# Two-layer transformer with feed-forward, windowed attention, matrix-memory and convolution branches

A Trainium2 kernel in raw Bass, and a series of changes to it. Each change is traced through the code, then its result is given.

Each of the two layers runs a feed-forward block, a mixer of attention, matrix memory and convolution, and a second feed-forward block over 512 tokens. The load queue `sp` streams weight slabs into two `raw` slots; the scalar engine copies each slab into a rounded high part `wh`, and the vector engine subtracts to get the low part `wl`. The tensor engine sums three products of high and low parts in PSUM, using the four `main` banks for projections and the four banks of `side` for transposes, attention and partial sums. Buffers are placed by hand and share addresses across phases. Counted semaphores, wrapped in `Signal`, order every hand-over between the engines and the DMA queue.

## The inputs

The reference program's inputs, by name, type and shape:

~~~text
x: float32 [1, 512, 1024]
positions: int32 [1, 512]
w_in: float32 [2, 1024, 7432]
b_in: float32 [2, 7432]
attn_sinks: float32 [2, 8]
mlstm_norm_w: float32 [2, 512]
conv_w: float32 [2, 3, 512]
w_branch: float32 [2, 3, 512, 1024]
w_out: float32 [2, 1024, 1024]
ffn1_w_gu: float32 [2, 1024, 5632]
ffn1_w_down: float32 [2, 2816, 1024]
ffn2_w_gu: float32 [2, 1024, 5632]
ffn2_w_down: float32 [2, 2816, 1024]
ln_w: float32 [2, 3, 1024]
ln_b: float32 [2, 3, 1024]
~~~

## The kernel

This version passes the check below. Parts that the changes do not touch are left out, as marked.

~~~python
from contextlib import ExitStack
import concourse.bass as bass
import numpy as np
from concourse import mybir
F32 = mybir.dt.float32
F32R = mybir.dt.float32r
I32 = mybir.dt.int32
ALU = mybir.AluOpType
ACT = mybir.ActivationFunctionType
AX = mybir.AxisListType
P = 128
SEQ, D, DEPTH = 512, 1024, 2
KD = D // P
DFF = 2816
KF = DFF // P
NB = SEQ // P
HD = 64
NQ, NKV = 8, 2
MH = 4
ROT = HD // 4
THETA = 500000.0
WB = 512
KB = WB // P
EPS = 1e-5
ALPHA = (2.0 * DEPTH) ** 0.25
NEG = -1e30
P_IN = 7432
TWO_PI = 2.0 * np.pi
C_AQ, C_AK, C_AV, C_MQ = 0, 512, 640, 768
C_MO, C_IF, C_CX = 2304, 2816, 2824
C_GATE = C_CX + 3 * WB
B_Q, B_K, B_MQ, B_MK, B_MO, B_CX, B_CC, B_CB, B_G = 0, 4, 6, 10, 18, 22, 26, 30, 34
PAR_NW = 58
PAR_CONV = PAR_NW + 4
PAR_SINK = PAR_CONV + 12
NPAR = PAR_SINK + 8
K_ID, K_ONE, K_MASK, K_PREV, K_OWNT, K_PREVT, K_MT, K_FREQ = 0, 128, 256, 384, 512, 640, 768, 896
K_HALF_PI = 897
K_EPS = K_HALF_PI + 1
NCONST = K_EPS + 1
S_FFN = KF + 12
S_MIX = 40
S_LAYER = 2 * S_FFN + S_MIX
HALF = D // 2
N_VG = P + 8 + 256
N_ROWS = P + 8 + WB
GROUPS_FFN = ((0, 4), (4, 4), (8, 4), (12, 4), (16, 4), (20, 2)), ((0, 2), (2, 4), (6, 4), (10, 4), (14, 4), (18, 4))
GROUPS_OUT = ((0, 4), (4, 4)), ((0, 4), (4, 4))
NORMS = 3 * DEPTH
BRANCH_ORDER = (2, 0, 1)
def build(nc, xT, x_in, positions, w_in, w_branch, w_out, gu1, down1, gu2, down2, ln_w, ln_b, par_in, const_in, bias_in, out):
    ctx = ExitStack()
    with ctx:
        base = (nc.sbuf_base + 127) // 128 * 128
        top = [base]
        def at(name, shape, dt, offset):
            return nc.alloc_sbuf_tensor_at(name, shape, dt, offset=offset)
        def place(name, shape, dt=F32):
            size = int(np.prod(shape[1:])) * 4
            t = at(name, shape, dt, top[0])
            top[0] += (size + 31) // 32 * 32
            return t
# ... lines 63 to 73 left out
        hl = place("hl", [P, KF, SEQ], F32R)
        def big(name, kb, shape, dt=F32):
            return at(name, shape, dt, big_at + int(kb * KB1))
        q = big("q", 0, [P, 4, SEQ])
# ... lines 78 to 100 left out
        yMl = big("yMl", 52.25, [P, 4, SEQ], F32R)
        mh = [big(f"mh{i}", (12, 20)[i], [P, 4, SEQ], F32R) for i in range(2)]
        ml = [big(f"ml{i}", (28, 60.25)[i], [P, 4, SEQ], F32R) for i in range(2)]
        CS = big("CS", 8, [P, 3, P + 1])
        ytmp = big("ytmp", 10, [P, SEQ])
        x0 = big("x0", 72, [P, KD, 256])
        sx = [at(f"sx{i}", [P, 4, P], F32, x_at + 2 * KB1 * i) for i in range(2)]
        pT = at("pT", [P, 2, SEQ], F32, x_at + 8 * KB1)
        const = place("const", [P, NCONST])
        cosT = place("cosT", [P, SEQ])
        sinT = place("sinT", [P, SEQ])
        par_all = place("par_all", [P, DEPTH, NPAR])
        kbias = place("kbias", [P, MH])
        cols = place("cols", [P, 5, 16])
# ... lines 115 to 133 left out
        t_at = top[0]
        def tmp(name, kb, shape, dt=F32):
            assert t_at + int(kb * KB1) + int(np.prod(shape[1:])) * 4 <= nc.sbuf_usable_end
            return at(name, shape, dt, t_at + int(kb * KB1))
# ... lines 138 to 153 left out
        own_turned, prev_turned = const[:, K_OWNT:K_OWNT + P], const[:, K_PREVT:K_PREVT + P]
        pm = [ctx.enter_context(nc.psum_tensor(f"main{i}", [P, SEQ], F32)) for i in range(4)]
        sd = ctx.enter_context(nc.psum_tensor("side", [P, 4, SEQ], F32))
        both_scores = sd[:, 0:2, :].rearrange("p b (j k) -> p (b j) k", j=2)
        prev_scores, own_scores = both_scores[:, :, 0:P], both_scores[:, :, P:2 * P]
        grows = nc.dram_tensor("grows", (DEPTH, 16, P), F32, kind="Internal").ap()
        spill = nc.dram_tensor("spill", (SEQ, D), F32, kind="Internal").ap()
        class Signal:
            def __init__(self, name, per_layer=0):
                self.sem = ctx.enter_context(nc.semaphore(name))
                self.name, self.per = name, per_layer
            def val(self, layer, count):
                assert layer * self.per + count > 0, self.name
                return layer * self.per + count
        class Order:
            def __init__(self, eng, own):
                self.eng, self.own = eng, own
                self.n, self.last = {}, None
            def up(self, sig=None):
                sig = sig or self.own
                self.n[sig] = self.n.get(sig, 0) + 1
                self.last = sig
                return sig.sem, 1
            def settle(self):
                self.eng.wait_ge(self.last.sem, self.n[self.last])
# ... lines 179 to 182 left out
        bias_in_ = Signal("bias_in_")
        const_in_ = Signal("const_in_")
        par_in_ = Signal("par_in_")
        w0_in = [Signal(f"w0_in{i}") for i in range(4)]
        w1_in = Signal("w1_in")
        x0_in = [Signal(f"x0_in{i}") for i in range(4)]
        begin_hi = Signal("begin_hi")
        begin_lo = Signal("begin_lo")
        xt_in = [Signal(f"xt_in{t}") for t in range(NB)]
        pos_in = Signal("pos_in")
        rows_in_ = Signal("rows_in_")
        spill_out = Signal("spill_out")
        x_back = [Signal(f"x_back{t}") for t in range(NB)]
# ... lines 196 to 275 left out
        def f32(a):
            return a.bitcast(F32)
        def slab_shape(g):
            n = g % S_LAYER
            if n >= S_FFN + S_MIX:
                n -= S_FFN + S_MIX
            if n < KF:
                return 8, 256
            if n < S_FFN:
                return (2 if n - KF in (5, 6) else 4), 512
            s = n - S_FFN
            if s < 2:
                return 4, N_VG
            if s == 4:
                return 8, 128
            if s >= 36 or (s >= 18 and (s - 18) % 3 == 2):
                return 4, 512
            return 8, 256
        def loads_of(g):
            return {S_FFN: 3, S_FFN + 1: 3, S_FFN + 2: 2, S_FFN + 3: 2}.get(g % S_LAYER, 1)
        arrived, so_far = [], [0, 0]
        for g_ in range(DEPTH * S_LAYER):
            so_far[g_ % 2] += 16 * loads_of(g_) if g_ else 0
            arrived.append(so_far[g_ % 2])
        def turn(v, t, b):
            return 8 * v - 4 + 2 * t + b + 1
        def half(n, h):
            k, c = slab_shape(n)
            return (0, k // 2 * c) if h == 0 else (k // 2 * c, k * c)
        def apart(eng):
            eng.sem_inc(passed.sem, 1)
        def pieces(n, h):
# ... lines 308 to 310 left out
            def read(j):
                return lambda t: t[:, a:b].rearrange("p (k b j c) -> p k j b c", b=2, j=2, c=HD)[:, :, j]
            def write(j):
                return lambda t: t[:, a:b].rearrange("p (k j b c) -> p k j b c", j=2, b=2, c=HD)[:, :, j]
# ... lines 315 to 317 left out
        def _(sp):
# ... lines 319 to 342 left out
            def tiles(w, layer):
                return w[layer].rearrange("(k p) n -> p k n", p=P)
            def gate_up(g, gu, layer, j, i):
                load(g, tiles(gu, layer)[:, :, i * 256 + j * DFF:i * 256 + j * DFF + 256])
            def rows(layer, j):
                for dst, src in ((lnw, ln_w), (lnb, ln_b)):
                    sp.dma_start(dst[:, :], src[layer, j].partition_broadcast(P)).then_inc(rows_in_.sem, 16)
            def token_tile(src, t):
                return src[P * t:P * t + P, :]
            def ffn(layer, f, gu, down, begun=0):
                n0 = layer * S_LAYER + f * (S_FFN + S_MIX)
                wd = tiles(down, layer)
                for i in range(KF // 2):
                    for j in range(2):
                        if 2 * i + j >= begun:
                            gate_up(n0 + 2 * i + j, gu, layer, j, i)
                j = 0
                for p, groups in enumerate(GROUPS_FFN):
                    for k0, kk in groups:
                        load(n0 + KF + j, wd[:, k0:k0 + kk, HALF * p:HALF * p + HALF])
                        j += 1
                        if j == 4:
                            sp.wait_ge(hid_l.sem, hid_l.val(layer, 22 * f + 22))
                            rows(layer, 2 * f)
                            if layer == 0 and f == 0:
                                sp.dma_start(positions_in[:, :], positions[0, :].partition_broadcast(P)).then_inc(pos_in.sem, 16)
                                for t in range(2):
                                    sp.dma_start(xt[:, t, :], token_tile(x_in, t)).then_inc(xt_in[t].sem, 16)
            first = tiles(gu1, 0)
            xT_k = xT.rearrange("(k p) t -> p k t", p=P)
            for i in range(4):
                sp.dma_start(raw[0][:, 512 * i:512 * i + 512].rearrange("p (k c) -> p k c", c=256),
                             first[:, 2 * i:2 * i + 2, 0:256]).then_inc(w0_in[i].sem, 16)
                sp.dma_start(x0[:, 2 * i:2 * i + 2, :], xT_k[:, 2 * i:2 * i + 2, 0:256]).then_inc(x0_in[i].sem, 16)
            for k0, kk, landed in ((0, 2, w1_in), (2, 2, raw_in[1][0]), (4, 4, raw_in[1][1])):
                sp.dma_start(raw[1][:, 256 * k0:256 * (k0 + kk)].rearrange("p (k c) -> p k c", c=256),
                             first[:, k0:k0 + kk, DFF:DFF + 256]).then_inc(landed.sem, 16)
            sp.dma_start(const[:, :], const_in).then_inc(const_in_.sem, 16)
            for t in (2, 3):
                sp.dma_start(xt[:, t, :], token_tile(x_in, t)).then_inc(xt_in[t].sem, 16)
            sp.dma_start(par_all[:, :, :], par_in.rearrange("l p n -> p l n")).then_inc(par_in_.sem, 16)
            for layer in range(DEPTH):
                ffn(layer, 0, gu1, down1, begun=2 if layer == 0 else 0)
                n1 = layer * S_LAYER + S_FFN
                wi, wo = tiles(w_in, layer), tiles(w_out, layer)
                for s in range(2):
# ... lines 389 to 391 left out
                for s in range(2, S_MIX):
# ... lines 393 to 416 left out
                    if s == 3:
                        for t in range(NB):
                            sp.wait_ge(z_ready.sem, NB * 3 * layer + t + 1)
                            sp.dma_start(token_tile(spill, t), xt[:, t, :]).then_inc(spill_out.sem, 16)
                    if s == 9:
                        sp.wait_ge(g_rows.sem, g_rows.val(layer, 1))
# ... lines 423 to 431 left out
                    if s == 32:
                        sp.wait_ge(m2_ps.sem, m2_ps.val(layer, MH))
                        rows(layer, 1)
                sp.wait_ge(mg_lo.sem, mg_lo.val(layer, KD))
                for t in range(NB):
                    sp.dma_start(xt[:, t, :], token_tile(spill, t)).then_inc(x_back[t].sem, 16)
                ffn(layer, 1, gu2, down2)
            for t in range(NB - 1):
                sp.wait_ge(z_ready.sem, NB * (NORMS - 1) + t + 1)
                sp.dma_start(token_tile(out, t), xt[:, t, :]).then_inc(out_done.sem, 16)
            for p in range(2):
                sp.wait_ge(z_ready.sem, NB * NORMS + p)
                sp.dma_start(token_tile(out, NB - 1)[:, HALF * p:HALF * p + HALF],
                             xt[:, NB - 1, HALF * p:HALF * p + HALF]).then_inc(out_done.sem, 16)
            sp.wait_ge(out_done.sem, 16 * (NB + 1))
        @block.scalar
        def _(act):
            o = Order(act, own_act)
            def split_half(g, h):
                slot = g % 2
                if h == 0 and g >= 2:
                    act.wait_ge(slab_done.sem, g - 1)
                act.wait_ge(raw_in[slot][h].sem, arrived[g])
                for get, put in pieces(g, h):
                    ins = act.activation(put(wh[slot]), get(raw[slot]), ACT.Copy)
                ins.then_inc(*o.up(w_hi))
            def split(g):
                for h in range(2):
                    split_half(g, h)
            def high(v, t):
                for b in range(2):
                    act.wait_ge(turned.sem, turn(v, t, b))
                    act.activation(xh[:, 4 * b:4 * b + 4, P * t:P * t + P],
                                   sd[:, 2 * (t % 2) + b, :].rearrange("p (c t) -> p c t", c=4),
                                   ACT.Copy).then_inc(*o.up(xhi_ready))
            def start():
                for i in range(4):
                    some, c = slice(512 * i, 512 * i + 512), slice(2 * i, 2 * i + 2)
                    act.wait_ge(w0_in[i].sem, 16)
                    act.activation(wh[0][:, some], raw[0][:, some], ACT.Copy).then_inc(*o.up(w_hi if i % 2 else begin_hi))
                    act.wait_ge(x0_in[i].sem, 16)
                    act.activation(xh[:, c, 0:256], x0[:, c, :], ACT.Copy).then_inc(*o.up(xhi_ready))
                act.wait_ge(w1_in.sem, 16)
                act.activation(wh[1][:, 0:512], raw[1][:, 0:512], ACT.Copy).then_inc(*o.up(begin_hi))
                act.wait_ge(raw_in[1][0].sem, 16)
                act.activation(wh[1][:, 512:1024], raw[1][:, 512:1024], ACT.Copy).then_inc(*o.up(w_hi))
                split_half(1, 1)
                high(0, 2)
                high(0, 3)
            def root(L, t):
                act.wait_ge(var_ready.sem, NB * L + t + 1)
                act.activation(lsd[:, t:t + 1], lag[:, t, 1:2], ACT.Sqrt,
                               bias=const[:, K_EPS:K_EPS + 1]).then_inc(*o.up(root_ready))
            def norm_tail(L, g):
                split(g)
# ... lines 487 to 499 left out
            def ffn(layer, f):
                n0 = layer * S_LAYER + f * (S_FFN + S_MIX)
                for i in range(KF // 2):
                    split(n0 + 2 * i + 2)
                    act.wait_ge(slab_done.sem, n0 + 2 * i + 1)
                    if n0 + i:
                        act.wait_ge(hid_f.sem, hid_f.val(layer, 22 * f + 2 * i))
                    for m in range(2):
                        act.activation(sil[m][:, :], pm[m][:, :], ACT.Silu).then_inc(*o.up(silu_ready))
                    for m in range(2):
                        act.wait_ge(hid_f.sem, hid_f.val(layer, 22 * f + 2 * i + m + 1))
                        act.activation(hh[:, 2 * i + m, :], hp[m][:, :], ACT.Copy).then_inc(*o.up(hid_h))
                    split(n0 + 2 * i + 3)
                if f == 0:
                    act.wait_ge(kb_ready.sem, kb_ready.val(layer, 1))
                for j in range(1, 10):
                    split(n0 + KF + j + 1)
                    if layer == 0 and f == 0 and j == 6:
                        act.wait_ge(angles_ready.sem, 1)
                        act.activation(turns[:, :], angle[:, :], ACT.Abs).then_inc(*o.up())
                        o.settle()
                        act.activation(sinT[:, :], angle[:, :], ACT.Sin)
                        act.activation(cosT[:, :], turns[:, :], ACT.Sin, bias=const[:, K_HALF_PI:K_HALF_PI + 1],
                                       scale=-1.0).then_inc(*o.up(table_ready))
                act.activation(lut[:, :], ident[:, 0:1], ACT.Sqrt)
                norm_tail(3 * layer + 2 * f, n0 + S_FFN - 1)
# ... lines 526 to 567 left out
                for j in range(4):
                    act.activation(b[:, j, :], own_scores[:, j, :], ACT.Exp, bias=nmx[:, j:j + 1], scale=float(HD) ** -0.5,
                                   accum_out=sums[:, j:j + 1])
                act.activation(es[:, :], es[:, :], ACT.Exp).then_inc(*o.up(sc_exp))
            def attn_out(layer, u):
                blk, jj = divmod(u, 2)
                act.wait_ge(o_ps.sem, o_ps.val(layer, u + 1))
                act.activation(yA[:, :, P * blk:P * blk + P].rearrange("p (g j) t -> p g j t", g=2)[:, :, jj],
                               sd[:, 3, 0:256].rearrange("p (a t) -> p a t", a=2), ACT.Copy).then_inc(*o.up(o_used))
            def mem1(layer, h):
                act.wait_ge(dm_ready.sem, dm_ready.val(layer, h + 1))
                for n in range(NB):
                    c = 4 * n + h
                    ins = act.activation(Dm[:, n, :], Dm[:, n, :], ACT.Exp, bias=cols[:, 0, c:c + 1])
                ins.then_inc(*o.up(dexp))
            def mem2(layer, h):
                act.wait_ge(m2_ps.sem, m2_ps.val(layer, h + 1))
                act.activation(numh[:, 0:3, :], sd[:, 1, 0:3 * P + 3].rearrange("p (n t) -> p n t", n=3)[:, :, 0:P], ACT.Copy)
                act.activation(numh[:, 3, :], sd[:, 3, 0:P], ACT.Copy).then_inc(*o.up(numl_ready))
            def mem3(layer, h):
                act.wait_ge(mvar.sem, mvar.val(layer, h + 1))
                act.activation(rst[:, :], rst[:, :], ACT.Sqrt).then_inc(*o.up(mstd))
            def mem4(layer, h):
                act.wait_ge(ym_ready.sem, ym_ready.val(layer, h + 1))
                act.activation(yMh[:, h, :], ytmp[:, :], ACT.Copy).then_inc(*o.up(ym_hi))
            def mixer(layer):
                n1 = layer * S_LAYER + S_FFN
                for s in range(S_MIX - 2):
                    if s:
                        split(n1 + s + 1)
                    if 8 <= s < 16:
                        attn_out(layer, s - 8)
                    if s >= 18 and s < 30:
                        h, r = divmod(s - 18, 3)
                        if r == 1:
                            mem3(layer, h)
                        if r == 2:
# ... lines 605 to 612 left out
                    elif s < 36:
# ... lines 614 to 622 left out
                        elif t >= 4:
                            for m in range(4):
                                k = 4 * (t - 4) + m
                                act.wait_ge(merged.sem, merged.val(layer, k + 1))
                                act.activation(mh[k // 4][:, k % 4, :], x[:, k, :], ACT.Copy).then_inc(*o.up(mg_hi))
                    if s == 5:
                        for i in range(4):
                            act.wait_ge(roped.sem, roped.val(layer, i + 1))
                            act.activation(qh[:, i, :], q[:, i, :], ACT.Copy).then_inc(*o.up(qk_hi))
                        memory_gates(layer, s)
                        act.wait_ge(roped.sem, roped.val(layer, 5))
                        act.activation(kh[:, :], kT[:, :], ACT.Copy).then_inc(*o.up(qk_hi))
                    if 6 <= s < 14:
                        attn_exp(layer, s - 6)
                    if s in (15, 16):
                        for c in (2 * (s - 15), 2 * (s - 15) + 1):
                            act.wait_ge(yc_f.sem, yc_f.val(layer, c + 1))
                            act.activation(yCh[:, c, :], convtmp[:, :], ACT.Copy).then_inc(*o.up(yc_hi))
                    if s == 23:
                        act.wait_ge(slab_done.sem, n1 + s + 1)
                        for c in range(4):
                            act.activation(yAh[:, c, :], yA[:, c, :], ACT.Copy).then_inc(*o.up(ya_hi))
                    if s >= 18 and s < 30 and (s - 18) % 3 == 0:
                        mem2(layer, (s - 18) // 3)
# ... lines 647 to 654 left out
        def _(pool):
            o = Order(pool, own_pool)
            G = nc.gpsimd
            def angles():
                an, tu, part = angle[:, :], turns[:, :], cosT[:, :]
                def then(ins, sig=None):
                    ins.then_inc(*o.up(sig))
                    o.settle()
                    apart(pool)
                pool.wait_ge(const_in_.sem, 16)
                pool.wait_ge(pos_in.sem, 16)
                then(G.tensor_copy(part, positions_in[:, :]))
# ... lines 667 to 678 left out
        def _(dve):
            o = Order(dve, own_dve)
            V = nc.vector
            def split_half(g, h):
                slot = g % 2
                dve.wait_ge(w_hi.sem, 2 * g + h + 1)
                for get, put in pieces(g, h):
                    ins = V.tensor_tensor(put(wl[slot]), get(raw[slot]), f32(put(wh[slot])), ALU.subtract)
                ins.then_inc(*o.up(w_lo))
            def split(g):
                for h in range(2):
                    split_half(g, h)
            def low(v, t):
                for b in range(2):
                    dve.wait_ge(xhi_ready.sem, 8 * v + 2 * t + b + 1)
                    some = (slice(None), slice(4 * b, 4 * b + 4), slice(P * t, P * t + P))
                    V.tensor_tensor(xl[some], sd[:, 2 * (t % 2) + b, :].rearrange("p (c t) -> p c t", c=4), f32(xh[some]),
                                    ALU.subtract).then_inc(*o.up(x_ready))
            def start():
                for i in range(4):
                    some, c = slice(512 * i, 512 * i + 512), slice(2 * i, 2 * i + 2)
                    dve.wait_ge((w_hi if i % 2 else begin_hi).sem, i // 2 + 1)
                    V.tensor_tensor(wl[0][:, some], raw[0][:, some], f32(wh[0][:, some]),
                                    ALU.subtract).then_inc(*o.up(w_lo if i % 2 else begin_lo))
                    dve.wait_ge(xhi_ready.sem, i + 1)
                    V.tensor_tensor(xl[:, c, 0:256], x0[:, c, :], f32(xh[:, c, 0:256]),
                                    ALU.subtract).then_inc(*o.up(x_ready))
                for i in range(2):
                    some = slice(512 * i, 512 * i + 512)
                    dve.wait_ge((w_hi if i else begin_hi).sem, 3)
                    V.tensor_tensor(wl[1][:, some], raw[1][:, some], f32(wh[1][:, some]),
                                    ALU.subtract).then_inc(*o.up(w_lo if i else begin_lo))
                split_half(1, 1)
                low(0, 2)
                low(0, 3)
            def part_of(L, p, t, done, ps):
                if t < NB - 1:
                    dve.wait_ge(part_done.sem, 6 * L + 3 * p + t + 1)
                else:
                    dve.wait_ge(slab_done.sem, done)
                some = xt[:, t, HALF * p:HALF * p + HALF]
                V.scalar_tensor_tensor(out=some, in0=some, scalar=ALPHA, in1=ps, op0=ALU.mult,
                                       op1=ALU.add).then_inc(*o.up(acc_free if p and t == NB - 1 else None))
                o.settle()
                V.bn_stats(lst[:, t, p, :], some).then_inc(*o.up())
            def first_part(L, t, done):
                if L % 3 == 1:
                    dve.wait_ge(x_back[t].sem, 16 * (L // 3 + 1))
                elif L == 0:
                    dve.wait_ge(xt_in[t].sem, 16)
                part_of(L, 0, t, done, sd[:, t, :])
            def stats(L, t, done):
# ... lines 731 to 734 left out
            def scale(L, t):
                o.settle()
                V.scalar_tensor_tensor(out=xt[:, t, :], in0=xt[:, t, :], scalar=lag[:, t, 0:1], in1=lnw[:, :],
                                       op0=ALU.subtract, op1=ALU.mult).then_inc(*o.up())
            def finish(L, t):
                dve.wait_ge(root_ready.sem, NB * L + t + 1)
# ... lines 741 to 743 left out
                for c in (slice(0, HALF), slice(HALF, D)) if last else (slice(0, D),):
                    V.scalar_tensor_tensor(out=xt[:, t, c], in0=xt[:, t, c], scalar=lri[:, t:t + 1], in1=lnb[:, c],
                                           op0=ALU.mult, op1=ALU.add).then_inc(*o.up(z_ready))
            def norm_tail(L, g, left=()):
                split(g)
# ... lines 749 to 772 left out
            def ffn(layer, f):
                n0 = layer * S_LAYER + f * (S_FFN + S_MIX)
                L = 3 * layer + 2 * f
                for i in range(KF // 2):
                    split(n0 + 2 * i + 2)
                    dve.wait_ge(slab_done.sem, n0 + 2 * i + 2)
                    for m in range(2):
                        dve.wait_ge(silu_ready.sem, silu_ready.val(layer, 22 * f + 2 * i + m + 1))
                        V.scalar_tensor_tensor(out=hp[m][:, :], in0=pm[2 + m][:, :], scalar=0.5, in1=sil[m][:, :],
                                               op0=ALU.mult, op1=ALU.mult).then_inc(*o.up(hid_f))
                    for m in range(2):
                        dve.wait_ge(hid_h.sem, hid_h.val(layer, 22 * f + 2 * i + m + 1))
                        c = 2 * i + m
                        V.tensor_tensor(hl[:, c, :], hp[m][:, :], f32(hh[:, c, :]), ALU.subtract).then_inc(*o.up(hid_l))
                    split(n0 + 2 * i + 3)
                if f == 0:
                    dve.wait_ge(par_in_.sem, 16)
                    V.tensor_scalar(kbias[:, :], par_all[:, layer, B_MK:B_MK + 4], float(P) ** -0.5, None,
                                    ALU.mult).then_inc(*o.up(kb_ready))
                for j in range(1, 10):
                    split(n0 + KF + j + 1)
                    if j == 6:
                        for t in range(NB):
                            first_part(L, t, n0 + KF + 6)
                norm_tail(L, n0 + S_FFN - 1)
# ... lines 798 to 807 left out
            def heads(a):
                return a.rearrange("p (h c) -> p h c", h=2)
# ... lines 810 to 830 left out
            def memory_gates(layer, s):
                if s == 2:
# ... lines 833 to 835 left out
                    V.scalar_tensor_tensor(out=gf, in0=gf, scalar=0.0, in1=gs[:, :],
                                           op0=ALU.min, op1=ALU.subtract).then_inc(*o.up(gates_tok))
                if s == 3:
                    dve.wait_ge(rows_ps.sem, rows_ps.val(layer, 1))
# ... lines 840 to 844 left out
                    o.settle()
                    V.tensor_tensor(ra[:, :], ri[:, :], rb[:, :], ALU.subtract).then_inc(*o.up())
                    o.settle()
                    V.tensor_tensor_scan(rloc[:, :], ra[:, :], ra[:, :], -3e38, ALU.max, ALU.max).then_inc(*o.up(scans))
                if s == 4:
# ... lines 850 to 852 left out
                    for n in range(NB):
# ... lines 854 to 857 left out
                        if n < NB - 1:
                            V.tensor_tensor(mrow[0:1, 36 + 4 * n:40 + 4 * n], b, g, ALU.add).then_inc(*o.up())
                    V.tensor_tensor(mrow[0:1, 64:80], mrow[0:1, 32:48], mrow[0:1, 48:64], ALU.subtract).then_inc(*o.up(decay_row))
                if s == 5:
                    dve.wait_ge(carry_ps.sem, carry_ps.val(layer, 1))
# ... lines 863 to 871 left out
            def four(a):
                return a.unsqueeze(1).broadcast_to([P, 4, P])
# ... lines 874 to 895 left out
                V.reciprocal(mx[:, :], sums[:, :]).then_inc(*o.up())
                o.settle()
                V.tensor_tensor(b[:, :, :], b[:, :, :], mx[:, :].unsqueeze(2).broadcast_to([P, 4, P]),
                                ALU.mult).then_inc(*o.up(p_ready))
            def attn_pT(layer, u):
                def turned_p(w):
                    return pT[:, w, :].rearrange("p (j t) -> p j t", j=4)
                dve.wait_ge(pT_ps.sem, pT_ps.val(layer, u + 1))
                if u < 2:
                    V.tensor_copy(pT[:, 1, :], sd[:, 2, :]).then_inc(*o.up(pT_dve))
                else:
                    V.tensor_tensor(turned_p(0), n4(sd[:, 2, :]), four(prev_turned), ALU.mult)
                    V.tensor_tensor(turned_p(1), n4(sd[:, 2, :]), four(own_turned), ALU.mult).then_inc(*o.up(pT_dve))
            def of_head(kind, h):
                return cols[:, kind, :].rearrange("p (n h) -> p n h", h=4)[:, :, h]
            def n4(a):
                return a.rearrange("p (n t) -> p n t", n=NB)
            def n3(a):
                return a[:, 0:3 * P + 3].rearrange("p (n t) -> p n t", n=3)
            def mem1(layer, h):
                dve.wait_ge(gb_in.sem, gb_in.val(layer, 16 * h + 16))
                mt = const[:, K_MT:K_MT + P].unsqueeze(1).broadcast_to([P, NB, P])
                V.scalar_tensor_tensor(out=Dm[:, :, :], in0=gb[:, :, :], scalar=-1.0, in1=mt,
                                       op0=ALU.mult, op1=ALU.add).then_inc(*o.up(dm_ready))
                dve.wait_ge(m1_ps.sem, m1_ps.val(layer, h + 1))
                V.tensor_tensor(kw[:, :, :], n4(sd[:, 2, :]), of_head(3, h).unsqueeze(2).broadcast_to([P, NB, P]),
                                ALU.mult).then_inc(*o.up())
                dve.wait_ge(dexp.sem, dexp.val(layer, h + 1))
                V.tensor_tensor(Dm[:, :, :], Dm[:, :, :], n4(sd[:, 0, :]), ALU.mult).then_inc(*o.up(s_ready))
# ... lines 925 to 1013 left out
            def mixer(layer):
                n1 = layer * S_LAYER + S_FFN
                L = 3 * layer + 1
                for s in range(S_MIX - 2):
# ... lines 1018 to 1037 left out
                    if s == 5:
# ... lines 1039 to 1046 left out
                        dve.wait_ge(qk_hi.sem, qk_hi.val(layer, 5))
                        V.tensor_tensor(kl[:, :], kT[:, :], f32(kh[:, :]), ALU.subtract).then_inc(*o.up(qk_lo))
                    if 7 <= s < 15:
                        attn_pT(layer, s - 7)
# ... lines 1051 to 1070 left out
                    if s == 23:
                        for c in range(4):
                            dve.wait_ge(ya_hi.sem, ya_hi.val(layer, c + 1))
                            V.tensor_tensor(yAl[:, c, :], yA[:, c, :], f32(yAh[:, c, :]), ALU.subtract).then_inc(*o.up(ya_lo))
                for t in range(NB - 1):
                    first_part(L, t, None)
# ... lines 1077 to 1083 left out
        def _(pe):
            T = nc.tensor
            def weights(g):
                kk, cw = slab_shape(g)
                return (w[g % 2][:, 0:kk * cw].rearrange("p (k c) -> p k c", c=cw) for w in (wh, wl))
# ... lines 1089 to 1092 left out
            def slab(g, banks, rh, rl, before_m=None, middle=None, between=None):
                kk, cw = slab_shape(g)
                W, L_ = weights(g)
# ... lines 1096 to 1111 left out
                ins.then_inc(slab_done.sem, 1)
            def xhk(k):
                return xh[:, k, :]
            def xlk(k):
                return xl[:, k, :]
            def turn_tile(v, t):
                if v:
                    pe.wait_ge(z_ready.sem, NB * (v - 1) + t + 1)
                    if t >= 2:
                        pe.wait_ge(x_ready.sem, 8 * v + 2 * (t - 2) + 2)
                else:
                    pe.wait_ge(xt_in[t].sem, 16)
                for b in range(2):
                    for c in range(4):
                        ins = T.transpose(sd[:, 2 * (t % 2) + b, P * c:P * c + P], xt[:, t, P * (4 * b + c):P * (4 * b + c) + P],
                                          ident)
                    ins.then_inc(turned.sem, 1)
            def first_rows(layer, v, g):
                def tile_of(t, s):
                    if s == 0:
                        pe.wait_ge(x_ready.sem, 8 * v + 2 * t + 2)
                    ins = rows_slab(g + s, pm[t][:, 0:N_VG], t, xhk, xlk, 4 * s, s == 0, s == 1)
                    if t == NB - 1:
# ... lines 1135 to 1152 left out
                    if t < NB - 1:
                        ins.then_inc(rows_at.sem, 1)
                ins.then_inc(slab_done.sem, 1)
            def first_pair(v, g):
                for part in range(2):
                    tokens = slice(256 * part, 256 * part + 256)
                    if v or part:
                        pe.wait_ge(x_ready.sem, 8 * v + 4 * part + 4)
                    for s in range(2):
                        W, L_ = weights(g + s)
                        if part == 0 and s == 1 and v:
                            pe.wait_ge(acc_free.sem, v)
                        for k in range(KD):
                            if part == 0:
                                if v:
                                    weights_ready(g + s, k)
                                elif s:
                                    if k in (0, 2, 4):
                                        pe.wait_ge((w_lo if k else begin_lo).sem, (3, 3, 4)[k // 2])
                                elif k % 2 == 0:
                                    pe.wait_ge((w_lo if k % 4 else begin_lo).sem, k // 4 + 1)
                                    pe.wait_ge(x_ready.sem, k // 2 + 1)
                                if v and k == 4:
                                    turn_tile(v, 2 + s)
                                elif s and not v and k in (4, 6):
                                    if k == 4:
                                        pe.wait_ge(const_in_.sem, 16)
                                    turn_tile(v, k // 2)
                            for m in range(2):
                                hi, lo = W[:, k, P * m:P * m + P], L_[:, k, P * m:P * m + P]
                                out = pm[2 * s + m][:, tokens]
                                T.matmul(out, hi, xh[:, k, tokens], start=k == 0, stop=False)
                                T.matmul(out, lo, xh[:, k, tokens], start=False, stop=False)
                                ins = T.matmul(out, hi, xl[:, k, tokens], start=False, stop=k == KD - 1)
                        if part:
                            ins.then_inc(slab_done.sem, 1)
            def rows_slab(g, ps, t, rh, rl, k0, first, last, ready=None):
                kk = slab_shape(g)[0]
                W, L_ = weights(g)
                tile = slice(P * t, P * t + P)
                for k in range(kk):
                    if t == 0:
                        weights_ready(g, k)
                        if ready is not None:
                            ready(k0 + k)
                    a, b = rh(k0 + k)[:, tile], rl(k0 + k)[:, tile]
                    T.matmul(ps, a, W[:, k, :], start=first and k == 0, stop=False)
                    T.matmul(ps, a, L_[:, k, :], start=False, stop=False)
                    ins = T.matmul(ps, b, W[:, k, :], start=False, stop=last and k == kk - 1)
                return ins
            def to_tokens(L, g, groups, rh, rl, ready):
# ... lines 1204 to 1216 left out
                (ka, _), (kb, _) = groups[1][-2:]
                for t in range(NB):
                    ins = rows_slab(g, pm[t][:, :], t, rh, rl, ka, len(groups[1]) == 2, False)
                    if t == NB - 1:
                        ins.then_inc(slab_done.sem, 1)
                    if t == 2 and L < NORMS - 1:
                        turn_tile(L + 1, 0)
                    ins = rows_slab(g + 1, pm[t][:, :], t, rh, rl, kb, False, True)
                    ins.then_inc(part_done.sem if t < NB - 1 else slab_done.sem, 1)
                    if t == 2 and L < NORMS - 1:
                        turn_tile(L + 1, 1)
            def ffn(layer, f):
                n0 = layer * S_LAYER + f * (S_FFN + S_MIX)
                first_pair(3 * layer + 2 * f, n0)
                for i in range(1, KF // 2):
                    pe.wait_ge(silu_ready.sem, silu_ready.val(layer, 22 * f + 2 * i))
                    slab(n0 + 2 * i, (0, 1), xhk, xlk)
                    pe.wait_ge(hid_f.sem, hid_f.val(layer, 22 * f + 2 * i))
                    slab(n0 + 2 * i + 1, (2, 3), xhk, xlk)
                to_tokens(3 * layer + 2 * f, n0 + KF, GROUPS_FFN, lambda k: hh[:, k, :], lambda k: hl[:, k, :],
                          lambda k: pe.wait_ge(hid_l.sem, hid_l.val(layer, 22 * f + k + 1)))
            def middle_job(layer, s):
# ... lines 1239 to 1252 left out
                if s == 6:
                    pe.wait_ge(exp_rows.sem, exp_rows.val(layer, 1))
                    apart(pe)
                    for i, row in enumerate((ra, rf, ri, rb)):
                        T.transpose(sd[:, 3, 16 * i:16 * i + 16], row[:, :], ident[0:16, 0:16])
                    T.matmul(sd[:, 3, 64:80], ones[0:1, :], mrow[0:1, 80:96], start=True, stop=True).then_inc(cols_ps.sem, 1)
                if 7 <= s < 15:
                    u = s - 7
                    b = sx[u % 2]
                    pe.wait_ge(p_ready.sem, p_ready.val(layer, u + 1))
                    if u == 0:
                        pe.wait_ge(cols_ready.sem, cols_ready.val(layer, 1))
                    for j in range(4):
                        ins = T.transpose(sd[:, 2, P * j:P * j + P], b[:, j, :], ident)
                    ins.then_inc(pT_ps.sem, 1)
                if 18 <= s < 30:
                    h, r = divmod(s - 18, 3)
# ... lines 1270 to 1290 left out
                if 17 <= s < 27 and (s - 17) % 3 == 0:
                    h = (s - 17) // 3
                    if h == 0:
                        pe.wait_ge(o_used.sem, o_used.val(layer, 8))
                        pe.wait_ge(pT_dve.sem, pT_dve.val(layer, 8))
                        pe.wait_ge(proj.sem, proj.val(layer, proj_count(9)))
                        pe.wait_ge(rows_used.sem, rows_used.val(layer, 2 * NB))
                    for n in range(NB):
                        c = slice(P * n, P * n + P)
                        T.matmul(sd[:, 0, c], mk[:, h, c], mq[:, h, c], start=True, stop=True)
                    for n in range(NB):
                        c = slice(P * n, P * n + P)
                        ins = T.transpose(sd[:, 2, c], mk[:, h, c], ident)
                    ins.then_inc(m1_ps.sem, 1)
            def end_job(layer, s):
                if 7 <= s < 15:
                    u = s - 7
                    blk = u // 2
                    pe.wait_ge(pT_dve.sem, pT_dve.val(layer, u + 1))
                    if u:
                        pe.wait_ge(o_used.sem, o_used.val(layer, u))
                    ws = (0, 1) if u >= 2 else (1,)
                    for g in range(2):
                        for w in ws:
                            for a in range(2):
                                ins = T.matmul(sd[HD * a:HD * a + HD, 3, P * g:P * g + P],
                                               vtok[:, blk - 1 + w, HD * g:HD * g + HD],
                                               pT[:, w, P * (2 * g + a):P * (2 * g + a) + P], start=w == ws[0], stop=w == 1)
                    ins.then_inc(o_ps.sem, 1)
                if 6 <= s < 14:
                    u = s - 6
                    blk, jj = divmod(u, 2)
                    if u == 0:
                        pe.wait_ge(qk_lo.sem, qk_lo.val(layer, 5))
                    else:
                        pe.wait_ge(sc_exp.sem, sc_exp.val(layer, u))
                    k0 = 1 if u < 2 else 0
                    keys = slice(P * (blk - 1 + k0), P * (blk + 1))
                    for a in range(2):
                        for i, (b, c) in enumerate(((qh, kh), (qh, kl), (ql, kh))):
                            for g in range(2):
                                half_ = slice(HD * g, HD * g + HD)
                                ins = T.matmul(sd[:, g, 256 * a + P * k0:256 * a + 256],
                                               b[half_, 2 * jj + a, P * blk:P * blk + P], c[half_, keys],
                                               start=i == 0, stop=i == 2)
                    ins.then_inc(sc_ps.sem, 1)
# ... lines 1337 to 1377 left out
def proj_count(s):
    return 2 * (s - 1) if s < 4 else 5 if s < 6 else 5 + 2 * (s - 5)
# ... lines 1380 to 1415 left out
def kernel(x, positions, w_in, b_in, attn_sinks, mlstm_norm_w, conv_w, w_branch, w_out,
# ... lines 1417 to 1431 left out
    args = [nc.dram_tensor(n, v.shape, mybir.dt.from_np(v.dtype), kind="ExternalInput").ap() for n, v in arrays.items()]
    out = nc.dram_tensor("out", (SEQ, D), F32, kind="ExternalOutput").ap()
# ... lines 1434 to 1437 left out
~~~

## The check

Each version is built for the chip and then run in the instruction-level simulator with its race detector on. The run must end, and the outputs must be finite and agree with the reference within bounds. A version can fail by a data race (a PSUM bank conflict among them), a semaphore race, a deadlock, NaN or inf, wrong values, a read of memory that it has not written, or a refusal by the build. The simulator fills memory that was never written with NaN and refuses most reads of bytes that still belong to an earlier tile.

## Change 1, to the kernel above

~~~diff
--- before.py
+++ after.py
@@ -104,6 +104,7 @@
         CS = big("CS", 8, [P, 3, P + 1])
         ytmp = big("ytmp", 10, [P, SEQ])
         x0 = big("x0", 72, [P, KD, 256])
+        x1 = big("x1", 64, [P, KD, 256])
         sx = [at(f"sx{i}", [P, 4, P], F32, x_at + 2 * KB1 * i) for i in range(2)]
         pT = at("pT", [P, 2, SEQ], F32, x_at + 8 * KB1)
         const = place("const", [P, NCONST])
@@ -186,6 +187,7 @@
         w0_in = [Signal(f"w0_in{i}") for i in range(4)]
         w1_in = Signal("w1_in")
         x0_in = [Signal(f"x0_in{i}") for i in range(4)]
+        x1_in = [Signal(f"x1_in{h}") for h in range(2)]
         begin_hi = Signal("begin_hi")
         begin_lo = Signal("begin_lo")
         xt_in = [Signal(f"xt_in{t}") for t in range(NB)]
@@ -298,7 +300,7 @@
             so_far[g_ % 2] += 16 * loads_of(g_) if g_ else 0
             arrived.append(so_far[g_ % 2])
         def turn(v, t, b):
-            return 8 * v - 4 + 2 * t + b + 1
+            return 8 * v - 8 + 2 * t + b + 1
         def half(n, h):
             k, c = slab_shape(n)
             return (0, k // 2 * c) if h == 0 else (k // 2 * c, k * c)
@@ -366,7 +368,7 @@
                             rows(layer, 2 * f)
                             if layer == 0 and f == 0:
                                 sp.dma_start(positions_in[:, :], positions[0, :].partition_broadcast(P)).then_inc(pos_in.sem, 16)
-                                for t in range(2):
+                                for t in range(NB):
                                     sp.dma_start(xt[:, t, :], token_tile(x_in, t)).then_inc(xt_in[t].sem, 16)
             first = tiles(gu1, 0)
             xT_k = xT.rearrange("(k p) t -> p k t", p=P)
@@ -377,9 +379,9 @@
             for k0, kk, landed in ((0, 2, w1_in), (2, 2, raw_in[1][0]), (4, 4, raw_in[1][1])):
                 sp.dma_start(raw[1][:, 256 * k0:256 * (k0 + kk)].rearrange("p (k c) -> p k c", c=256),
                              first[:, k0:k0 + kk, DFF:DFF + 256]).then_inc(landed.sem, 16)
+            for h in range(2):
+                sp.dma_start(x1[:, 4 * h:4 * h + 4, :], xT_k[:, 4 * h:4 * h + 4, 256:512]).then_inc(x1_in[h].sem, 16)
             sp.dma_start(const[:, :], const_in).then_inc(const_in_.sem, 16)
-            for t in (2, 3):
-                sp.dma_start(xt[:, t, :], token_tile(x_in, t)).then_inc(xt_in[t].sem, 16)
             sp.dma_start(par_all[:, :, :], par_in.rearrange("l p n -> p l n")).then_inc(par_in_.sem, 16)
             for layer in range(DEPTH):
                 ffn(layer, 0, gu1, down1, begun=2 if layer == 0 else 0)
@@ -476,8 +478,9 @@
                 act.wait_ge(raw_in[1][0].sem, 16)
                 act.activation(wh[1][:, 512:1024], raw[1][:, 512:1024], ACT.Copy).then_inc(*o.up(w_hi))
                 split_half(1, 1)
-                high(0, 2)
-                high(0, 3)
+                for c in range(0, KD, 2):
+                    act.wait_ge(x1_in[c // 4].sem, 16)
+                    act.activation(xh[:, c:c + 2, 256:512], x1[:, c:c + 2, :], ACT.Copy).then_inc(*o.up(xhi_ready))
             def root(L, t):
                 act.wait_ge(var_ready.sem, NB * L + t + 1)
                 act.activation(lsd[:, t:t + 1], lag[:, t, 1:2], ACT.Sqrt,
@@ -709,8 +712,10 @@
                     V.tensor_tensor(wl[1][:, some], raw[1][:, some], f32(wh[1][:, some]),
                                     ALU.subtract).then_inc(*o.up(w_lo if i else begin_lo))
                 split_half(1, 1)
-                low(0, 2)
-                low(0, 3)
+                for c in range(0, KD, 2):
+                    dve.wait_ge(xhi_ready.sem, 4 + c // 2 + 1)
+                    V.tensor_tensor(xl[:, c:c + 2, 256:512], x1[:, c:c + 2, :], f32(xh[:, c:c + 2, 256:512]),
+                                    ALU.subtract).then_inc(*o.up(x_ready))
             def part_of(L, p, t, done, ps):
                 if t < NB - 1:
                     dve.wait_ge(part_done.sem, 6 * L + 3 * p + t + 1)
@@ -1115,12 +1120,9 @@
             def xlk(k):
                 return xl[:, k, :]
             def turn_tile(v, t):
-                if v:
-                    pe.wait_ge(z_ready.sem, NB * (v - 1) + t + 1)
-                    if t >= 2:
-                        pe.wait_ge(x_ready.sem, 8 * v + 2 * (t - 2) + 2)
-                else:
-                    pe.wait_ge(xt_in[t].sem, 16)
+                pe.wait_ge(z_ready.sem, NB * (v - 1) + t + 1)
+                if t >= 2:
+                    pe.wait_ge(x_ready.sem, 8 * v + 2 * (t - 2) + 2)
                 for b in range(2):
                     for c in range(4):
                         ins = T.transpose(sd[:, 2 * (t % 2) + b, P * c:P * c + P], xt[:, t, P * (4 * b + c):P * (4 * b + c) + P],
@@ -1156,7 +1158,7 @@
             def first_pair(v, g):
                 for part in range(2):
                     tokens = slice(256 * part, 256 * part + 256)
-                    if v or part:
+                    if v:
                         pe.wait_ge(x_ready.sem, 8 * v + 4 * part + 4)
                     for s in range(2):
                         W, L_ = weights(g + s)
@@ -1174,10 +1176,8 @@
                                     pe.wait_ge(x_ready.sem, k // 2 + 1)
                                 if v and k == 4:
                                     turn_tile(v, 2 + s)
-                                elif s and not v and k in (4, 6):
-                                    if k == 4:
-                                        pe.wait_ge(const_in_.sem, 16)
-                                    turn_tile(v, k // 2)
+                            elif not v and s == 0 and k % 2 == 0:
+                                pe.wait_ge(x_ready.sem, 4 + k // 2 + 1)
                             for m in range(2):
                                 hi, lo = W[:, k, P * m:P * m + P], L_[:, k, P * m:P * m + P]
                                 out = pm[2 * s + m][:, tokens]
@@ -1220,6 +1220,8 @@
                     if t == NB - 1:
                         ins.then_inc(slab_done.sem, 1)
                     if t == 2 and L < NORMS - 1:
+                        if L == 0:
+                            pe.wait_ge(const_in_.sem, 16)
                         turn_tile(L + 1, 0)
                     ins = rows_slab(g + 1, pm[t][:, :], t, rh, rl, kb, False, True)
                     ins.then_inc(part_done.sem if t < NB - 1 else slab_done.sem, 1)
~~~

Tokens 256 to 511 of the first input now arrive already transposed through a new buffer `x1`, replacing the transposes of `xt` tiles 2 and 3, and the `xt` loads of those two tiles move later. Two things are to be checked: whether `x1` shares no bytes with a buffer live at the start, and whether the counts of `turned`, `xhi_ready` and `x_ready` match every wait under the new `turn`.

`x1` holds 8 × 256 fp32 values, 8 KiB per partition, so it spans 64 to 72 of the `big` region, and `x0` begins at 72. Of the printed placements, `hl` covers it, a feed-forward tensor, and `ml[1]` at 60.25 to 68.25 crosses it, and that is a mixer tensor. The first `slab_done` follows the matmuls of part 1, which wait for `x_ready` at 8, and the scalar and vector engines have then read all of `x1`. The vector engine first writes `hl` after a wait for `slab_done` at 2, and the mixer comes later still, so the overlap is harmless.

`turn_tile` now runs only for `v` of 1 and up, with 4 tiles × 2 increments each. `turn(1, 0, 0)` is 1, `turn(1, 3, 1)` is 8 and `turn(2, 0, 0)` is 9, which match.

In `start`, `xhi_ready` gets four increments from `x0` and four from `x1`. The vector engine waits for 5 to 8 and raises `x_ready` to 8; `first_pair` waits for 5 to 8 at `k` 0, 2, 4, 6. `low(1, 0)` starts at 9. The first transpose, `turn_tile(1, 0)`, has `const_in_` ahead of it, and each `xt_in[t]` gets its 16 from one load. Every count agrees.

Verdict: it passes the check.

Result: the version passed the check.

## Change 2, to the kernel above

~~~diff
--- before.py
+++ after.py
@@ -105,7 +105,7 @@
         ytmp = big("ytmp", 10, [P, SEQ])
         x0 = big("x0", 72, [P, KD, 256])
         sx = [at(f"sx{i}", [P, 4, P], F32, x_at + 2 * KB1 * i) for i in range(2)]
-        pT = at("pT", [P, 2, SEQ], F32, x_at + 8 * KB1)
+        pT = at("pT", [P, 2, 2, SEQ], F32, x_at + 8 * KB1)
         const = place("const", [P, NCONST])
         cosT = place("cosT", [P, SEQ])
         sinT = place("sinT", [P, SEQ])
@@ -571,9 +571,9 @@
                 act.activation(es[:, :], es[:, :], ACT.Exp).then_inc(*o.up(sc_exp))
             def attn_out(layer, u):
                 blk, jj = divmod(u, 2)
-                act.wait_ge(o_ps.sem, o_ps.val(layer, u + 1))
+                act.wait_ge(o_ps.sem, o_ps.val(layer, 2 * blk + 2))
                 act.activation(yA[:, :, P * blk:P * blk + P].rearrange("p (g j) t -> p g j t", g=2)[:, :, jj],
-                               sd[:, 3, 0:256].rearrange("p (a t) -> p a t", a=2), ACT.Copy).then_inc(*o.up(o_used))
+                               sd[:, 3, 256 * jj:256 * jj + 256].rearrange("p (a t) -> p a t", a=2), ACT.Copy).then_inc(*o.up(o_used))
             def mem1(layer, h):
                 act.wait_ge(dm_ready.sem, dm_ready.val(layer, h + 1))
                 for n in range(NB):
@@ -595,7 +595,8 @@
                 for s in range(S_MIX - 2):
                     if s:
                         split(n1 + s + 1)
-                    if 8 <= s < 16:
+                    if 9 <= s < 17 and s % 2:
+                        attn_out(layer, s - 9)
                         attn_out(layer, s - 8)
                     if s >= 18 and s < 30:
                         h, r = divmod(s - 18, 3)
@@ -899,10 +900,10 @@
                                 ALU.mult).then_inc(*o.up(p_ready))
             def attn_pT(layer, u):
                 def turned_p(w):
-                    return pT[:, w, :].rearrange("p (j t) -> p j t", j=4)
+                    return pT[:, u % 2, w, :].rearrange("p (j t) -> p j t", j=4)
                 dve.wait_ge(pT_ps.sem, pT_ps.val(layer, u + 1))
                 if u < 2:
-                    V.tensor_copy(pT[:, 1, :], sd[:, 2, :]).then_inc(*o.up(pT_dve))
+                    V.tensor_copy(pT[:, u % 2, 1, :], sd[:, 2, :]).then_inc(*o.up(pT_dve))
                 else:
                     V.tensor_tensor(turned_p(0), n4(sd[:, 2, :]), four(prev_turned), ALU.mult)
                     V.tensor_tensor(turned_p(1), n4(sd[:, 2, :]), four(own_turned), ALU.mult).then_inc(*o.up(pT_dve))
@@ -1260,6 +1261,8 @@
                     u = s - 7
                     b = sx[u % 2]
                     pe.wait_ge(p_ready.sem, p_ready.val(layer, u + 1))
+                    if u:
+                        pe.wait_ge(pT_dve.sem, pT_dve.val(layer, u))
                     if u == 0:
                         pe.wait_ge(cols_ready.sem, cols_ready.val(layer, 1))
                     for j in range(4):
@@ -1303,20 +1306,20 @@
                         ins = T.transpose(sd[:, 2, c], mk[:, h, c], ident)
                     ins.then_inc(m1_ps.sem, 1)
             def end_job(layer, s):
-                if 7 <= s < 15:
-                    u = s - 7
-                    blk = u // 2
-                    pe.wait_ge(pT_dve.sem, pT_dve.val(layer, u + 1))
-                    if u:
-                        pe.wait_ge(o_used.sem, o_used.val(layer, u))
-                    ws = (0, 1) if u >= 2 else (1,)
-                    for g in range(2):
-                        for w in ws:
-                            for a in range(2):
-                                ins = T.matmul(sd[HD * a:HD * a + HD, 3, P * g:P * g + P],
-                                               vtok[:, blk - 1 + w, HD * g:HD * g + HD],
-                                               pT[:, w, P * (2 * g + a):P * (2 * g + a) + P], start=w == ws[0], stop=w == 1)
-                    ins.then_inc(o_ps.sem, 1)
+                if 7 <= s < 15 and s % 2 == 0:
+                    blk = (s - 8) // 2
+                    if blk:
+                        pe.wait_ge(o_used.sem, o_used.val(layer, 2 * blk))
+                    ws = (0, 1) if blk else (1,)
+                    for jj in range(2):
+                        pe.wait_ge(pT_dve.sem, pT_dve.val(layer, 2 * blk + jj + 1))
+                        for g in range(2):
+                            for w in ws:
+                                for a in range(2):
+                                    ins = T.matmul(sd[HD * a:HD * a + HD, 3, 256 * jj + P * g:256 * jj + P * g + P],
+                                                   vtok[:, blk - 1 + w, HD * g:HD * g + HD],
+                                                   pT[:, jj, w, P * (2 * g + a):P * (2 * g + a) + P], start=w == ws[0], stop=w == 1)
+                        ins.then_inc(o_ps.sem, 1)
                 if 6 <= s < 14:
                     u = s - 6
                     blk, jj = divmod(u, 2)
~~~

Attention output matmuls are issued once per pair of units, with `pT` doubled and each unit given its own half of `sd[:, 3, :]`. Two things are to be checked: whether `o_ps`, `o_used` and `pT_dve` order every reuse of `sd[:, 3, :]`, `sd[:, 2, :]` and `pT` without a circular wait, and whether the larger `pT` overlaps no live buffer above `x_at + 8 * KB1`.

For pair `b`, `end_job` at step 2b+8 waits for `o_used` at 2b, then writes columns `256 * jj` onward, raising `o_ps` to 2b+1 and 2b+2. The scalar engine reads both halves at step 2b+9, each after `o_ps` at 2b+2. The Trainium skill's page "PSUM — Partial Sum Buffer" forbids two engines in one bank and quadrant, whatever the columns; that count keeps them apart. The `o_used` of 2b comes from step 2b+7, and `pT_dve` at 2b+2 needs no tensor work later than the transposes of `middle_job` at step 2b+8, so no circle forms.

Transposes of unit `u` into `sd[:, 2, :]` wait for `pT_dve` at `u`. Half `u % 2` of `pT` is rewritten after unit `u + 2`'s transposes at step u+9; unit `u`'s matmuls stand no later than step u+8, and matmuls complete in program order.

`pT` now spans `x_at` + 8 to + 16 KiB, and `sx[1]` ends at + 4. That span equals four 2 KiB rows `x[:, k, :]`, which the scalar engine reads after `merged`, past attention. Tiles 2 and 3 of `xt` lie there too, but the vector engine waits for `spill_out` at `16 * NB * (layer + 1)` at step 6, before it first writes `pT`, and `xt` is loaded again only after `mg_lo`, so the overlay is safe.

Verdict: it passes the check.

Result: the version passed the check.

## Change 3, on top of change 2

~~~diff
--- before.py
+++ after.py
@@ -1261,8 +1261,6 @@
                     u = s - 7
                     b = sx[u % 2]
                     pe.wait_ge(p_ready.sem, p_ready.val(layer, u + 1))
-                    if u:
-                        pe.wait_ge(pT_dve.sem, pT_dve.val(layer, u))
                     if u == 0:
                         pe.wait_ge(cols_ready.sem, cols_ready.val(layer, 1))
                     for j in range(4):
~~~

The wait on `pT_dve` ahead of the transposes into `sd[:, 2, :]` in `middle_job` is removed. Two things are to be checked: whether `p_ready` for unit `u` is raised only after `attn_pT` of unit `u - 1` has read `sd[:, 2, :]`, and whether the `pT_dve` waits left in `end_job` cover the units that `p_ready` does not.

The code that raises `p_ready` for unit `u` takes `V.reciprocal(mx[:, :], sums[:, :])`, and `sums` is the `accum_out` of `attn_exp`, fed by the score matmuls of `end_job` at step u+6. In the kernel printed at the top, that `end_job` waits for `pT_dve.val(layer, u)` before those matmuls. If the vector engine issued unit `u`'s normalisation ahead of `attn_pT` for unit `u - 1`, it would wait on its own later work, and that kernel would never end; it passes. Neither diff moves a vector call, and that queue is strict FIFO. So `p_ready` at `u + 1` follows the reads of `sd[:, 2, :]` for unit `u - 1`.

In `end_job`, even step u+6 has `blk` = u/2 − 1 and waits for `pT_dve` at `2 * blk + 2`, which is `u`. This covers units 2, 4 and 6 a second time. Odd units get no such wait and rest on `p_ready`, which holds for them. The matmuls still wait for `2 * blk + jj + 1` before reading `pT`. Every reuse of the bank stays ordered.

Verdict: it passes the check.

Result: the version passed the check.

## Change 4, on top of change 2

~~~diff
--- before.py
+++ after.py
@@ -595,8 +595,7 @@
                 for s in range(S_MIX - 2):
                     if s:
                         split(n1 + s + 1)
-                    if 9 <= s < 17 and s % 2:
-                        attn_out(layer, s - 9)
+                    if 8 <= s < 16:
                         attn_out(layer, s - 8)
                     if s >= 18 and s < 30:
                         h, r = divmod(s - 18, 3)
~~~

The scalar engine calls `attn_out` once per step for `s` from 8 to 15, instead of twice on odd steps. Two things are to be checked: whether the `o_ps` count awaited for even `u` can be reached without work the scalar engine issues after that wait, and whether the `o_used` wait in `end_job` still covers both halves of `sd[:, 3, :]`.

Unit `u` = 2b is now handled at scalar step 2b+8, where `attn_out` waits for `o_ps` at 2b+2. The tensor engine raises that in `end_job` at its own step 2b+8, after `pT_dve` at 2b+2. That count needs the transposes of unit 2b+1 in `middle_job` at step 2b+8, hence `p_ready` at 2b+2, hence `attn_exp` of unit 2b+1, which the scalar engine calls at step 2b+7. Slab `n1` + 2b+8 was split at scalar step 2b+7, and the `o_used` of 2b comes from `attn_out` of unit 2b−1 at that step too. `attn_exp` of unit 2b+2, which follows the wait, feeds only the next pair. The count is reachable.

Units 0 to 7 raise `o_used` once each, at steps 8 to 15, so the wait for 8 at `s` of 17 is met. Pair `b`'s wait for 2b covers unit 2b−2 in the first half and unit 2b−1 in the second. Reads of pair `b` start with both of its matmul groups finished, and the next group cannot start before 2b+2. The bank is never shared.

Verdict: it passes the check.

Result: the version passed the check.

## Change 5, on top of change 1

~~~diff
--- before.py
+++ after.py
@@ -1158,7 +1158,7 @@
             def first_pair(v, g):
                 for part in range(2):
                     tokens = slice(256 * part, 256 * part + 256)
-                    if v:
+                    if v or part:
                         pe.wait_ge(x_ready.sem, 8 * v + 4 * part + 4)
                     for s in range(2):
                         W, L_ = weights(g + s)
~~~

`first_pair` waits on `x_ready` at the start of its second token half when `v` is zero too, as it already does for later `v`. Two things are to be checked: whether `x_ready` reaches 8 in `start` without needing matmuls that come after this wait, and whether the later per-`k` waits on `x_ready` agree with that count.

With `v` at 0 and `part` at 1, the added wait asks for `x_ready` at 8 × 0 + 4 + 4 = 8. In `start`, the vector engine raises it four times from `x0` and four times from `x1`. Its waits there are `w_hi`, `begin_hi` and `xhi_ready`. The scalar engine's part of `start` waits on the load signals `w0_in`, `x0_in`, `w1_in`, `raw_in[1]` and `x1_in`. `split_half(1, 1)` has `h` of 1 and `g` of 1, so its `slab_done` wait is not emitted; on the vector side it needs `w_hi` at 4, which is 2 from slab 0 and 2 from slab 1. No step needs a matmul, so 8 is reached whatever the tensor engine does.

The per-`k` waits in part 1, for `s` of 0, ask for `4 + k // 2 + 1`: 5, 6, 7 and 8 at `k` of 0, 2, 4 and 6. All are at most 8, so they are met on arrival. For `v` of 1 and up the emitted waits are the same as in the version it starts from. The order only becomes stricter, and no wait is unreachable.

Verdict: it passes the check.

Result: the version passed the check.

## Change 6, to the kernel above

~~~diff
--- before.py
+++ after.py
@@ -573,7 +573,7 @@
                 blk, jj = divmod(u, 2)
                 act.wait_ge(o_ps.sem, o_ps.val(layer, u + 1))
                 act.activation(yA[:, :, P * blk:P * blk + P].rearrange("p (g j) t -> p g j t", g=2)[:, :, jj],
-                               sd[:, 3, 0:256].rearrange("p (a t) -> p a t", a=2), ACT.Copy).then_inc(*o.up(o_used))
+                               sd[:, 3, 256 * jj:256 * jj + 256].rearrange("p (a t) -> p a t", a=2), ACT.Copy).then_inc(*o.up(o_used))
             def mem1(layer, h):
                 act.wait_ge(dm_ready.sem, dm_ready.val(layer, h + 1))
                 for n in range(NB):
~~~

`attn_out` now reads columns `256 * jj` to `256 * jj + 256` of `sd[:, 3, :]` instead of always the first 256. Two things are to be checked: whether `end_job` writes unit `u`'s output to the columns that `attn_out` reads for both values of `jj`, and whether `o_used` still signals that the columns `end_job` next overwrites have been read.

`end_job` writes `sd[HD * a:HD * a + HD, 3, P * g:P * g + P]` with `g` of 0 and 1, which is columns 0 to 255 for every unit; `jj` does not appear. `attn_out` takes `jj` from `divmod(u, 2)`, so for even units it reads 0 to 255 and for units 1, 3, 5 and 7 it reads 256 to 511. The matmuls of those units write nothing there. The columns hold older finite numbers: `turn_tile(L + 1, 1)`, for one, fills all 512 columns of `sd[:, 3, :]` with transposed `xt`. The copy puts such data into chunks 1 and 3 of `yA` in every block, half of the attention output.

`o_used` is still raised once per unit, on the copy that follows `o_ps` at `u + 1`, and `end_job` for the next unit still waits for it. The two engines therefore never meet in the bank. For odd units, though, the signal follows a read of other columns, so the true result in 0 to 255 is overwritten unread. `yAh` and `yAl` carry the stale half onward, and the output is finite but wrong.

Verdict: it gives wrong values.

Result: the version gave wrong values.

~~~text
output 0 (1, 512, 1024): relative error 6.980e-02 (under 2e-2 is asked for); farthest at (0, 8, 99): -0.4333532750606537 for -1.1708155870437622
~~~

## Change 7, to the kernel above

~~~diff
--- before.py
+++ after.py
@@ -1260,6 +1260,8 @@
                     u = s - 7
                     b = sx[u % 2]
                     pe.wait_ge(p_ready.sem, p_ready.val(layer, u + 1))
+                    if u:
+                        pe.wait_ge(pT_dve.sem, pT_dve.val(layer, u))
                     if u == 0:
                         pe.wait_ge(cols_ready.sem, cols_ready.val(layer, 1))
                     for j in range(4):
~~~

`middle_job` gains a wait on `pT_dve` for unit `u - 1` ahead of the transposes of unit `u` into `sd[:, 2, :]`. Two things are to be checked: whether `attn_pT` can raise `pT_dve` to that count without anything the tensor engine issues after this wait, and whether `pT_dve.val(layer, u)` names the right count in both layers.

Unit `u`'s transposes stand in `middle_job` at step u+7. One step earlier, `end_job` at u+6 works on unit `u - 1` and issues `pe.wait_ge(pT_dve.sem, pT_dve.val(layer, u + 1))` with its own `u` one lower, so it awaits `val(layer, u)`. The new line asks for that count again. `attn_pT` of unit `u - 1` raises it after `pT_ps` at `u`, which comes from the transposes of step u+6. Those were issued before the new wait, and nothing after it is needed.

`attn_pT` increments `pT_dve` once per unit: on the `tensor_copy` for `u < 2`, and on the second `tensor_tensor` otherwise. That makes 8 per layer, and the wait at `s` of 17 names `pT_dve.val(layer, 8)`. The new line uses the same `Signal` and the same expression with counts 1 to 7, so in either layer it gives the number that `end_job` has already awaited. `if u:` skips unit 0, so the assertion in `val` never sees zero. The wait is met on arrival.

Verdict: it passes the check.

Result: the version passed the check.
